# A change to a kernel

A Trainium2 kernel in Tile. Each change is traced through the code before it is run; then its result is given, and at the end why.

## The inputs

From the reference program:

~~~python
D_MODEL = 1024
BATCH = 1
SEQ = 512
DEPTH = 2
N_A_LAYERS = DEPTH // 2
N_B_LAYERS = DEPTH - N_A_LAYERS
N_DENSE_FFN = (DEPTH + 1) // 2
N_MOE_FFN = DEPTH // 2
S5_GROUP = 16
S5_GROUPS = D_MODEL // S5_GROUP
S5_STATE = 64
S5_DT_MIN = 1e-3
S5_DT_MAX = 1e-1
MLA_HEADS = 8
QK_NOPE = 128
QK_ROPE = 64
V_DIM = 128
Q_LORA = 256
KV_LORA = 128
ROPE_THETA = 10000.0
Q_BLOCK = 128
FFN_DIM = 2816
N_EXPERTS = 8
TOP_K = 2
EXPERT_DIM = 3584
ROUTE_BLOCK = 128
ALPHA = (2.0 * DEPTH) ** 0.25
BETA = (8.0 * DEPTH) ** -0.25
LN_EPS = 1e-5
RMS_EPS = 1e-6
kernel_name = 'yoco_s5_mla_moe_deepnorm'
~~~

The reference program's inputs, by name, type and shape:

~~~text
x: float32 [1, 512, 1024]
s5_lam_re: float32 [1, 64, 64]
s5_lam_im: float32 [1, 64, 64]
s5_log_step: float32 [1, 64]
s5_b_re: float32 [1, 64, 64, 16]
s5_b_im: float32 [1, 64, 64, 16]
s5_c_re: float32 [1, 64, 16, 64]
s5_c_im: float32 [1, 64, 16, 64]
s5_d: float32 [1, 1024]
s5_w_glu: float32 [1, 1024, 2048]
mla_q_w_a: float32 [1, 1024, 256]
mla_q_norm: float32 [1, 256]
mla_q_w_b: float32 [1, 256, 1536]
mla_o_w: float32 [1, 1024, 1024]
kv_w_a: float32 [1024, 192]
kv_norm: float32 [128]
kv_w_b: float32 [128, 2048]
ffn_w_in: float32 [1, 1024, 5632]
ffn_w_out: float32 [1, 2816, 1024]
moe_router: float32 [1, 1024, 8]
moe_w_in: float32 [1, 8, 1024, 7168]
moe_w_out: float32 [1, 8, 3584, 1024]
ln_g: float32 [2, 2, 1024]
ln_b: float32 [2, 2, 1024]
~~~

## The kernel

This version passes the check below. Parts that the changes do not touch are left out, as marked.

~~~python
import math
from contextlib import ExitStack
import concourse.bass as bass
import concourse.tile as tile
from concourse import mybir
F = mybir.dt.float32
R = mybir.dt.float32r
H = mybir.dt.float16
I32 = mybir.dt.int32
AF = mybir.ActivationFunctionType
OP = mybir.AluOpType
AX = mybir.AxisListType
D = 1024
KD = 8
SEQ = 512
TT = 4
G, NP, GC = 64, 64, 16
# ... lines 18 to 25 left out
NCH = ED // CH
# ... lines 27 to 44 left out
    def __getitem__(self, key):
        k = key[1]
        if isinstance(k, slice):
            return self.t[k.start // 4][(key[0], slice(k.start % 4, k.start % 4 + k.stop - k.start)) + key[2:]]
        return self.t[k // 4][(key[0], k % 4) + key[2:]]
class Stream:
    def __init__(self, k, chunks):
        self.k, self.chunks = k, chunks
        self.raw, self.out = {}, {}
        self.loaded = self.split = 0
    def load(self, upto):
        while self.loaded < min(upto, len(self.chunks)):
            i = self.loaded
            dst = self.k.big.tile([128, 2048], F, name="raw", tag="r8", bufs=6)
            for ap, lo, hi, view in self.chunks[i]:
                d = dst[:, lo:hi]
                self.k.nc.sync.dma_start(view(d) if view else d, ap)
            self.raw[i] = dst
            self.loaded += 1
    def convert(self, upto, alloc=None, eng=None, scale=None):
        nc = self.k.nc
        eng = eng or nc.vector
        while self.split < min(upto, len(self.chunks)):
            i = self.split
            self.load(i + 1)
            n = max(c[2] for c in self.chunks[i])
            raw = self.raw.pop(i)[:, :n]
            if alloc:
                hi, lo = (t[:, :n] for t in alloc())
            else:
                w = self.k.wp.tile([128, 2, 2048], R, name="wf", tag="wf", bufs=2)
                hi, lo = w[:, 0, :n], w[:, 1, :n]
            parts = len(scale) if scale else 1
            for j in range(parts):
                c = slice(j * n // parts, (j + 1) * n // parts)
                if scale:
                    nc.scalar.activation(hi[:, c], raw[:, c], AF.Copy, scale=scale[j])
                    nc.vector.scalar_tensor_tensor(lo[:, c], raw[:, c], scale[j], hi[:, c].bitcast(F), op0=OP.mult,
                                                   op1=OP.subtract)
                else:
                    nc.scalar.activation(hi[:, c], raw[:, c], AF.Copy)
                    eng.tensor_sub(lo[:, c], raw[:, c], hi[:, c].bitcast(F))
            self.out[i] = (hi, lo)
            self.split += 1
    def get(self, i, ahead=True):
        self.convert(i + (2 if ahead else 1))
        self.load(i + 4)
        return self.out.pop(i)
class Kernel:
    def __init__(self, tc, A, out, dev=None):
        self.tc, self.nc, self.A, self.out = tc, tc.nc, A, out
        self.dev = dev or {}
        self.pools = []
    def pool(self, name, side, **kw):
        p = self.tc.alloc_tile_pool(name=name, bufs=1, side=side, **kw)
        self.pools.append(p)
        return p
# ... lines 102 to 105 left out
    def dump(self, name, ap):
        if name in self.dev.get("dump", {}):
            self.nc.sync.dma_start(self.dev["dump"][name], ap)
    def consts(self):
# ... lines 110 to 113 left out
        self.ident = p.tile([128, 128], F, name="ident")
        nc.vector.tensor_scalar(self.ident, jp, 0.0, None, op0=OP.is_equal)
        self.identr = p.tile([128, 128], R, name="identr")
        nc.vector.tensor_scalar(self.identr, jp, 0.0, None, op0=OP.is_equal)
# ... lines 118 to 121 left out
        self.before = p.tile([128, 128], H, name="before")
        nc.vector.tensor_scalar(self.before, jp, 0.0, None, op0=OP.is_gt)
# ... lines 124 to 128 left out
    def rsqrt(self, vs, mul, add):
# ... lines 130 to 136 left out
        for _ in range(3):
            if n == 1:
                for v, h, y, t in w:
                    V.scalar_tensor_tensor(t, y, y, h, op0=OP.mult, op1=OP.mult)
            else:
                for v, h, y, t in w:
                    V.tensor_mul(t, y, y)
                for v, h, y, t in w:
                    V.tensor_mul(t, t, h)
# ... lines 146 to 156 stand in the diff
        m = self.ln_sq(x, sums)
        yield
        self.ln_norm([m])
        yield
        self.ln_gb(x)
        yield
    def ln_sq(self, x, sums):
# ... lines 164 to 166 left out
        if sums.shape[1] == 2:
            V.tensor_scalar(nm, sums[:, 0:1], sums[:, 1:2], -1.0 / D, op0=OP.add, op1=OP.mult)
        else:
            V.tensor_reduce(nm, sums, axis=AX.X, op=OP.add)
            V.tensor_scalar(nm, nm, -1.0 / D, None, op0=OP.mult)
# ... lines 172 to 174 left out
    def ln_norm(self, ms):
        nc = self.nc
        rs = self.rsqrt([ss for _, _, ss in ms], 1.0 / D, 1e-5)
        nbs = [self.small([128, 1], "ln_nb") for _ in ms]
        for (x, nm, ss), r, nb in zip(ms, rs, nbs):
            nc.vector.tensor_mul(nb, nm, r)
        for (x, nm, ss), r, nb in zip(ms, rs, nbs):
            nc.scalar.activation(x, x, AF.Identity, scale=r, bias=nb)
    def ln_gb(self, x, cut=LNS):
        nc = self.nc
        g, b = self.gb[:, 0], self.gb[:, 1]
        for eng, c in ((nc.vector, slice(0, cut)), (nc.gpsimd, slice(cut, D))):
            eng.tensor_mul(x[:, c], x[:, c], g[:, c])
            eng.tensor_add(x[:, c], x[:, c], b[:, c])
    def bank(self, name="ps"):
        return self.ps.tile([128, 512], F, name=name, tag="ps", bufs=8)
    def transpose_tt(self, src, tt):
        nc = self.nc
        for hf in range(2):
            p = self.bank()
            for i in range(4):
                k = hf * 4 + i
                nc.tensor.transpose(p[:, i * 128:(i + 1) * 128], src[:, k * 128:(k + 1) * 128], self.ident)
            pv = p.rearrange("p (k t) -> p k t", k=4)
            hi = self.xh[:, hf * 4:hf * 4 + 4, tt * 128:(tt + 1) * 128]
            nc.scalar.activation(hi, pv, AF.Copy)
            nc.vector.tensor_sub(self.xl[:, hf * 4:hf * 4 + 4, tt * 128:(tt + 1) * 128], pv, hi.bitcast(F))
    def mm3(self, out, lh, ll, rh, rl, first, last, **kw):
        mm = self.nc.tensor.matmul
        mm(out, lh, rh, start=first, stop=False, **kw)
        mm(out, lh, rl, start=False, stop=False, **kw)
        mm(out, ll, rh, start=False, stop=last, **kw)
    def glu_chunks(self):
        w = self.A["s5_w_glu"][0].rearrange("(k g r c) (v n) -> k r g c v n", k=4, r=2, c=GC, v=2)
        return [[(w[kp, r, :, :, v, q * 256:(q + 1) * 256], o + v * 256, o + (v + 1) * 256, None)
                 for kp in (k2, k2 + 1) for r in range(2) for v in range(2) for o in ((kp - k2) * 1024 + r * 512,)]
                for q in range(4) for k2 in (0, 2)]
    def glu_mms(self, acc, tt, kp, w):
        ts = slice(tt * 128, (tt + 1) * 128)
        for j in range(2):
            k = 2 * kp + j
            o = k % 4 * 512
            self.mm3(acc, self.xh[:, k, ts], self.xl[:, k, ts], w[0][:, o:o + 512], w[1][:, o:o + 512], k == 0, k == KD - 1)
    def glu_quarter(self, q, st, before=None):
# ... lines 219 to 225 stand in the diff
                self.glu_mms(acc[tt], tt, kp, w)
                if kp == 3:
                    self.glu_evac(q, tt, acc[tt])
    def glu_last(self, st):
        ws = [st.get(6), st.get(7, False)]
        ln = []
        for tt in range(TT):
            acc = self.bank("glu")
            for kp in range(4):
                self.glu_mms(acc, tt, kp, ws[kp // 2])
            if tt == TT - 1:
                del ws
            self.glu_evac(3, tt, acc)
            ln.append(self.ln(self.X[:, tt], self.lsum[:, tt]))
            next(ln[tt])
            if tt:
                next(ln[tt - 1])
            if tt < TT - 1:
                next(ln[tt])
            if tt == 2:
                self.transpose_tt(self.X[:, 0], 0)
        first = [st.get(self.c_ffn, False)]
        next(ln[3])
        self.transpose_tt(self.X[:, 1], 1)
        next(ln[3])
        first.append(st.get(self.c_ffn + 1, False))
        return first
    def glu_evac(self, q, tt, acc):
        nc = self.nc
        sg = self.tp.tile([128, 256], F, name="glu_s", tag="glu_s", bufs=2)
        nc.scalar.activation(sg, acc[:, 256:], AF.Sigmoid)
        nc.vector.tensor_mul(sg, acc[:, :256], sg)
        x = self.X[:, tt, q * 256:(q + 1) * 256]
        nc.vector.scalar_tensor_tensor(x, x, ALPHA, sg, op0=OP.mult, op1=OP.add, accum_out=self.lsum[:, tt, q:q + 1])
    def ffn_chunks(self):
        w = self.A["ffn_w_in"][0].rearrange("(k p) (v f) -> p k v f", p=128, v=2)
        c = []
        for f in range(NF):
            c.append([(w[:, :, v, f * 128:(f + 1) * 128], v * 1024, (v + 1) * 1024,
                       lambda d: d.rearrange("p (k f) -> p k f", k=KD)) for v in range(2)])
        w = self.A["ffn_w_out"][0].rearrange("(f p) d -> p f d", p=128)
        for f in range(0, NF, 2):
            c.append([(w[:, f:f + 2], 0, 2048, lambda d: d.rearrange("p (f d) -> p f d", f=2))])
        return c
    def ffn_in(self, st, first):
        for f in range(2):
            self.ffn_f(f, first[f], 0, 256)
            self.transpose_tt(self.X[:, 2 + f], 2 + f)
        for f in range(2):
            self.ffn_f(f, first[f], 256, 512)
        first.clear()
        for f in range(2, NF):
            self.ffn_f(f, st.get(self.c_ffn + f), 0, 512)
    def ffn_f(self, f, w, t0, t1):
        nc = self.nc
        wh, wl = w
        n = t1 - t0
        pg, pu = self.bank()[:, :n], self.bank()[:, :n]
        for v, p in enumerate((pg, pu)):
            for k in range(KD):
                c = slice(v * 1024 + k * 128, v * 1024 + (k + 1) * 128)
                self.mm3(p, wh[:, c], wl[:, c], self.xh[:, k, t0:t1], self.xl[:, k, t0:t1], k == 0, k == KD - 1)
# ... lines 288 to 290 left out
        if f // 2 not in self.h:
            h = self.slot("ffh", low=f // 2 >= 9).rearrange("p (a f t) -> p a f t", a=2, f=2)
            self.h[f // 2] = (h[:, 0], h[:, 1])
        hh, hl = (h[:, f % 2, t0:t1] for h in self.h[f // 2])
        nc.scalar.activation(hh, sg, AF.Copy)
        nc.vector.tensor_sub(hl, sg, hh.bitcast(F))
    def slot(self, name, dtype=R, low=False):
        shape = [128, 4096 if dtype == H else 2048]
        if low:
            return self.sl.tile(shape, dtype, name=name, tag="s8", bufs=2)
        return self.sp.tile(shape, dtype, name=name, tag="s8", bufs=9)
    def ffn_out(self, st):
        nchunk = NF // 2
        acc = [[self.bank() for _ in range(2)] for _ in range(TT)]
        for c in range(nchunk - 2):
            w = st.get(self.c_ffn + NF + c)
            h = self.h.pop(c)
            for tt in range(TT):
                self.out_mms(acc[tt], h, tt, w, c == 0, False)
        w = [st.get(self.c_ffn + NF + c, c == nchunk - 2) for c in (nchunk - 2, nchunk - 1)]
        hs = [self.h.pop(c) for c in (nchunk - 2, nchunk - 1)]
        for tt in range(TT):
            for i in range(2):
                self.out_mms(acc[tt], hs[i], tt, w[i], False, i == 1)
            yield acc[tt]
    def out_mms(self, acc, a, tt, w, first, last):
        ts = slice(tt * 128, (tt + 1) * 128)
        for k in range(2):
            for hf in range(2):
                s = slice(k * D + hf * 512, k * D + (hf + 1) * 512)
                self.mm3(acc[hf], a[0][:, k, ts], a[1][:, k, ts], w[0][:, s], w[1][:, s], first and k == 0, last and k == 1)
    def residual(self, tt, acc):
        sums = self.small([128, 2], "res_s")
        for hf in range(2):
            x = self.X[:, tt, hf * 512:(hf + 1) * 512]
            self.nc.vector.scalar_tensor_tensor(x, x, ALPHA, acc[hf], op0=OP.mult, op1=OP.add,
                                                accum_out=sums[:, hf:hf + 1])
        return self.ln(self.X[:, tt], sums)
    def mla_chunks(self):
# ... lines 330 to 332 left out
        for kk in range(2):
            c.append([(wk[:, 4 * kk:4 * kk + 4], 0, 768, lambda d: d.rearrange("p (k n) -> p k n", k=4)),
                      (wq[:, 4 * kk:4 * kk + 4], 768, 1792, lambda d: d.rearrange("p (k n) -> p k n", k=4))])
        wb = self.A["mla_q_w_b"][0].rearrange("(k p) (h n) -> p k h n", p=128, n=192)
        c.append([(wb[:, k, :, 128:192], k * 512, (k + 1) * 512, lambda d: d.rearrange("p (h n) -> p h n", n=64))
                  for k in range(2)])
        c.append([(wb[:, k, :, 0:128], k * 1024, (k + 1) * 1024, lambda d: d.rearrange("p (h n) -> p h n", n=128))
                  for k in range(2)])
        w = self.A["kv_w_b"].rearrange("p (h v n) -> p h v n", h=HEADS, v=2)
        for v in range(2):
            c.append([(w[:, :, v], 0, 1024, lambda d: d.rearrange("p (h n) -> p h n", h=HEADS))])
        w = self.A["mla_o_w"][0].rearrange("(f p) d -> p f d", p=128)
        for f in range(0, HEADS, 2):
            c.append([(w[:, f:f + 2], 0, 2048, lambda d: d.rearrange("p (f d) -> p f d", f=2))])
        return c
    def mla_setup(self):
# ... lines 349 to 354 left out
        nc.sync.dma_start(self.gq[:, 0:2], bass.AP(tensor=q.tensor, offset=q.offset, ap=[[1, 128], [128, 2]]))
        kvn = self.A["kv_norm"]
        nc.sync.dma_start(self.gq[:, 2:3], bass.AP(tensor=kvn.tensor, offset=kvn.offset, ap=[[1, 128], [1, 1]]))
        nc.gpsimd.tensor_scalar(self.gq[:, 0:2], self.gq[:, 0:2], 1.0 / math.sqrt(192.0), None, op0=OP.mult)
        view = lambda t: t.rearrange("p (k t) -> p k t", k=4)
        self.ch, self.cl = view(self.slot("ch")), view(self.slot("cl"))
        self.qa = [view(self.slot("qa")) for _ in range(2)]
        self.nt = self.slot("nt", F)
        self.rq = [self.slot("rq", F, low=True) for _ in range(2)]
    def mla_a(self, tt, wa):
        nc = self.nc
        p = self.bank()
        ts = slice(tt * 128, (tt + 1) * 128)
        for k in range(KD):
            for c0, c1, n, base in ((0, 192, 192, 0), (192, 448, 256, 768)):
                wh, wl = wa[k // 4]
                o = base + (k % 4) * n
                self.mm3(p[:, c0:c1], self.xh[:, k, ts], self.xl[:, k, ts], wh[:, o:o + n], wl[:, o:o + n],
# ... lines 373 to 377 left out
        nc.scalar.activation(self.junk[:, :128], p[:, :128], AF.Square, scale=128.0 ** -0.5, accum_out=ss[:, 0:1])
        nc.scalar.activation(self.junk[:, :256], p[:, 192:448], AF.Square, scale=1.0 / 16.0, accum_out=ss[:, 1:2])
        nc.scalar.activation(kr[:, 0], p[:, 128:192].rearrange("p (v n) -> p v n", v=2), AF.Copy)
# ... lines 381 to 385 left out
        cos = self.cs[:, tt, 0, None, :].to_broadcast([128, 2, 32])
        sw = bass.AP(tensor=k2.tensor, offset=k2.offset + 32, ap=[k2.ap[0], [-32, 2], [1, 32]])
# ... lines 388 to 393 left out
    def mla_a2(self, tt, n4):
        nc = self.nc
        ts = slice(tt * 128, (tt + 1) * 128)
        p = self.bank()
        for i in range(4):
            nc.tensor.transpose(p[:, i * 128:(i + 1) * 128], n4[:, i * 128:(i + 1) * 128], self.ident)
        pv = p.rearrange("p (k t) -> p k t", k=4)
        nc.scalar.activation(self.ch[:, :, ts], pv, AF.Copy)
        nc.vector.tensor_sub(self.cl[:, :, ts], pv, self.ch[:, :, ts].bitcast(F))
    def mla_rope_q(self, tt, w):
        nc = self.nc
        wh, wl = w
        ts = slice(tt * 128, (tt + 1) * 128)
        p = self.bank()
        for k in range(2):
            self.mm3(p, self.ch[:, k, ts], self.cl[:, k, ts], wh[:, k * 512:(k + 1) * 512],
                     wl[:, k * 512:(k + 1) * 512], k == 0, k == 1)
# ... lines 411 to 415 left out
        cos = self.cs[:, tt, 0, None, :].to_broadcast([128, 2, 32])[:, None].to_broadcast([128, HEADS, 2, 32])
        sin = self.cs[:, tt, 1:3][:, None].to_broadcast([128, HEADS, 2, 32])
        sw = bass.AP(tensor=p4.tensor, offset=p4.offset + 32, ap=[p4.ap[0], [64, HEADS], [-32, 2], [1, 32]])
# ... lines 419 to 422 left out
        nc.scalar.activation(qs[:, :, 0].bitcast(R), q3, AF.Copy)
        P.tensor_sub(qs[:, :, 1], q3, qs[:, :, 0])
    def mla_rope_t(self, tt):
        nc = self.nc
        ts = slice(tt * 128, (tt + 1) * 128)
        for hf in range(2):
            pt = self.bank()
            for i in range(4):
                o = 1024 + (hf * 4 + i) * 128
                nc.tensor.transpose(pt[:, i * 128:(i + 1) * 128], self.rq[tt % 2][:, o:o + 128], self.ident)
            nc.scalar.activation(self.qa[hf][:, :, ts], pt.rearrange("p (h t) -> p h t", h=4), AF.Copy)
    def mla_v(self, hg, dst, w):
        nc = self.nc
        vh, vl = (d.rearrange("p (t n) -> p t n", t=TT) for d in dst)
        hs = slice(hg * 512, hg * 512 + 512)
        for tt in range(TT):
            ts = slice(tt * 128, (tt + 1) * 128)
            p = self.bank()
            self.mm3(p, self.ch[:, 2, ts], self.cl[:, 2, ts], w[0][:, hs], w[1][:, hs], True, True)
            nc.scalar.activation(vh[:, tt], p, AF.Copy)
            nc.vector.tensor_sub(vl[:, tt], p, vh[:, tt].bitcast(F))
        self.v[hg] = (vh, vl)
    def mla_qk(self, h, wq, wk):
        nc = self.nc
        out = self.slot("qk").rearrange("p (a t) -> p a t", a=4)
        p = [self.bank() for _ in range(2)]
# ... lines 449 to 453 left out
        for i in range(2):
            nc.scalar.activation(out[:, 2 * i], p[i], AF.Copy)
            nc.vector.tensor_sub(out[:, 2 * i + 1], p[i], out[:, 2 * i].bitcast(F))
        return out
    def mla_scores(self, h, qb, qk):
# ... lines 459 to 461 left out
        p = self.bank()
        mm = nc.tensor.matmul
        qa = self.qa[h // 4][:, h % 4, qs]
        self.mm3(p[:, :n], qk[:, 0, qs], qk[:, 1, qs], qk[:, 2, :n], qk[:, 3, :n], True, False)
        mm(p[:, qs], self.identr, self.maskr, start=False, stop=False, skip_group_check=True)
        mm(p[:, :n], qa, self.ch[:, 3, :n], start=False, stop=False)
        mm(p[:, :n], qa, self.cl[:, 3, :n], start=False, stop=True)
        return p
    def mla_soft(self, qb, p):
# ... lines 471 to 473 left out
        nc.vector.tensor_reduce(nm, p[:, :n], axis=AX.X, op=OP.max, negate=True)
# ... lines 475 to 481 left out
        if qb == 3:
            nc.scalar.activation(e, e, AF.Copy, scale=r)
        elif qb == 2:
            nc.vector.tensor_scalar(e, e, r, None, op0=OP.mult)
        else:
            nc.gpsimd.tensor_mul(e, e, r.to_broadcast([128, n]))
        yield False
    def mla_pt(self, qb):
        nc = self.nc
        p = self.bank()
        for kb in range(qb + 1):
            ks = slice(kb * 128, (kb + 1) * 128)
            nc.tensor.transpose(p[:, ks], self.e[qb][:, ks], self.ident)
# ... lines 495 to 497 left out
        nc.scalar.activation(hi, pv, AF.Copy)
        return lambda: nc.vector.tensor_sub(lo, pv, hi.bitcast(F))
    def mla_pv(self, h):
        nc = self.nc
        vh, vl = self.v[h // 4]
        hs = slice((h % 4) * 128, (h % 4 + 1) * 128)
        ph, pl = (t.rearrange("p (k t) -> p k t", k=4) for t in self.pt)
        p = self.bank()
        mm = nc.tensor.matmul
        mm(p, vh[:, 0, hs], ph[:, 0], start=True, stop=False)
        for kb in range(1, 4):
            s = slice(kb * 128, 512)
            self.mm3(p[:, s], vh[:, kb, hs], vl[:, kb, hs], ph[:, kb, s], pl[:, kb, s], False, False,
                     skip_group_check=True)
        mm(p, vh[:, 0, hs], pl[:, 0], start=False, stop=False)
        mm(p, vl[:, 0, hs], ph[:, 0], start=False, stop=True)
        nc.scalar.activation(self.xh[:, h], p, AF.Copy)
        nc.vector.tensor_sub(self.xl[:, h], p, self.xh[:, h].bitcast(F))
    def mla(self, st):
        nc = self.nc
        c0 = self.c_mla
        X = self.X
        ln = []
        for tt, acc in enumerate(self.ffn_out(st)):
            ln.append(self.residual(tt, acc))
            next(ln[tt])
            if tt:
                next(ln[tt - 1])
            next(ln[tt])
            if tt in (0, 1):
                st.convert(c0 + 1 + tt, alloc=lambda: (self.slot("wah"), self.slot("wal")), eng=nc.gpsimd)
            if tt == 2:
                self.transpose_tt(X[:, 0], 0)
        self.tp.release()
        self.mla_setup()
        wa = [st.out.pop(c0 + i) for i in range(2)]
        self.transpose_tt(X[:, 1], 1)
        next(ln[3])
        self.load_gb(1, 0)
# ... lines 537 to 539 left out
        def a2(tt):
            self.mla_a2(tt, n4.pop(tt))
        a(0)
        self.transpose_tt(X[:, 2], 2)
        a(1)
        st.convert(c0 + 3, scale=[self.gq[:, k:k + 1] for k in range(2)])
        wr = st.out.pop(c0 + 2)
        a2(0)
        self.transpose_tt(X[:, 3], 3)
# ... lines 549 to 553 left out
        self.dump("x2", X)
        st.convert(c0 + 4, scale=[self.gq[:, k:k + 1] for k in range(2)])
        wq = st.out.pop(c0 + 3)
# ... lines 557 to 561 left out
        st.load(c0 + 6)
        def halves(low):
            t = self.slot("wkv", low=low)
            return t[:, :1024], t[:, 1024:]
        skv = [self.gq[:, 2:3]]
        st.convert(c0 + 5, alloc=lambda: halves(False), scale=skv)
        st.convert(c0 + 6, alloc=lambda: halves(False), scale=skv)
        wk, wv = st.out.pop(c0 + 4), st.out.pop(c0 + 5)
# ... lines 570 to 572 left out
        del wr
# ... lines 574 to 577 left out
        self.mla_v(0, [self.big.tile([128, 2048], R, name="v0", tag="r8", bufs=6) for _ in range(2)], wv)
        self.mla_v(1, [self.slot("v1") for _ in range(2)], wv)
        del wv
        self.mla_rope_t(3)
        self.rq = None
        self.pt = [self.slot("pt", low=True) for _ in range(2)]
        ep = self.pool("softmax", "left")
        self.e = [ep.tile([128, (qb + 1) * 128], F, name=f"e{qb}") for qb in range(TT)]
        st.load(c0 + 8)
        soft = []
        for h in range(HEADS + 1):
            if h == HEADS:
                wq = wk = qk = self.qa = self.ch = self.cl = None
            for qb in range(TT):
                if h:
                    low = self.mla_pt(qb)
                soft = [m for m in soft if next(m)]
                if h:
                    low()
                if h < HEADS:
                    soft.append(self.mla_soft(qb, self.mla_scores(h, qb, qk)))
                    next(soft[-1])
# ... lines 600 to 621 left out
        for tt in range(TT):
# ... lines 623 to 630 left out
            ln = self.residual(tt, acc)
# ... lines 632 to 721 left out
        for tt in range(TT):
# ... lines 723 to 751 left out
        for tt in range(TT):
# ... lines 753 to 808 left out
        for tt in range(TT):
# ... lines 810 to 857 left out
    def moe_conv(self, i, part):
# ... lines 859 to 861 left out
        raw = self.mraw.pop((i, part))
# ... lines 863 to 869 left out
        nc.scalar.activation(hi, raw, AF.Copy, scale=WS)
        self.mlo.append((3 * i + part, lo, raw, hi))
    def moe_lo(self):
        if self.mlo:
            n, lo, raw, hi = self.mlo.pop(0)
# ... lines 875 to 888 left out
        sg = self.hp.tile([128, max(CAPS)], F, name="hs", tag="hs", bufs=3)[:, :cap]
# ... lines 890 to 897 left out
    def moe_out(self, i):
# ... lines 899 to 906 left out
        for ft in range(2):
            hh, hl = self.mh.pop((i, ft))
            first, last = c == 0 and ft == 0, c == NCH - 1 and ft == 1
# ... lines 910 to 955 left out
        for tt in range(TT):
# ... lines 957 to 963 left out
        for tt in range(TT):
# ... lines 965 to 972 left out
        for _ in range(2):
# ... lines 974 to 976 left out
    def moe(self, late):
# ... lines 978 to 995 left out
        at = [0] * len(PLAN)
        rows = []
# ... lines 998 to 1073 left out
        for tt in range(TT):
# ... lines 1075 to 1084 left out
    def general(self, flag):
# ... lines 1086 to 1089 left out
        with tc.If(reg > 0):
# ... lines 1091 to 1100 left out
            for e in range(NE):
                wi = self.A["moe_w_in"][0, e].rearrange("(k p) (v f) -> p k v f", p=128, v=2)
                wo = self.A["moe_w_out"][0, e].rearrange("(f p) d -> p f d", p=128)
                with tc.For_i(0, ED // 128, 1) as f:
# ... lines 1105 to 1108 left out
                    nc.sync.dma_start(w2, wo[:, bass.ds(f, 1)].rearrange("p o d -> p (o d)"))
                    b = [ps.tile([128, 512], F, name="gp", tag="gp", bufs=6) for _ in range(2)]
# ... lines 1111 to 1123 left out
            for tt in range(TT):
                sums = self.small([128, 1], "fin_s")
                V.tensor_reduce(sums, acc[:, tt], axis=AX.X, op=OP.add)
                list(self.ln(acc[:, tt], sums))
# ... lines 1128 to 1130 left out
    def s5_loads(self):
        nc = self.nc
        A = self.A
        p = self.r2
        self.b = p.tile([128, 2, 32, GC], F, name="b")
        self.prm_in = p.tile([96, 128], F, name="prm_in")
        self.ls = p.tile([96, 2], F, name="ls")
        pair = lambda a: a[0].rearrange("(g r) p -> g (r p)", r=2)
        nc.sync.dma_start(self.ls[64:96], A["s5_log_step"][0].rearrange("(g r) -> g r", r=2))
        nc.scalar.dma_start(self.prm_in[0:32], pair(A["s5_lam_re"]))
        nc.sync.dma_start(self.prm_in[32:64], pair(A["s5_lam_im"]))
# ... lines 1142 to 1145 left out
        self.bz = self.big.tile([128, 2 * 16 * 64 + GC], F, name="s5_bz", tag="r8", bufs=6)
        nc.gpsimd.memset(self.bz, 0.0)
        self.cin = self.big.tile([128, 2048], F, name="cin", tag="r8", bufs=6).rearrange(
            "q (i k r p) -> q i k r p", i=2, k=8, r=2)
        for i, n in enumerate(("s5_c_re", "s5_c_im")):
            src = A[n][0].rearrange("g c p -> (g c) p").rearrange("(k q) p -> q k p", q=128)
            for r in range(2):
                nc.sync.dma_start(self.cin[:, i, :, r], src)
        x = A["x"][0].rearrange("(j t) d -> j t d", t=L)
        self.xj = []
        for q in range(2):
# ... lines 1157 to 1159 left out
            self.xj.append(t)
    def s5_tile(self, name, shape=(128, 32), dtype=F):
        return self.r2.tile(list(shape), dtype, name="s5_" + name)
    def s5_params(self):
        nc = self.nc
        V = nc.vector
        T = self.s5_tile
        MAGIC = 12582912.0
        V.tensor_copy(self.prm_in[64:96].rearrange("p (r s) -> p r s", r=2),
                      self.ls[64:96, :, None].to_broadcast([32, 2, 64]))
        ps = self.bank()
        nc.tensor.transpose(ps[:, :96], self.prm_in, self.ident[:96, :96])
        prm = T("prm", (128, 3, 32))
        V.tensor_copy(prm, ps[:, :96].rearrange("p (a g) -> p a g", a=3))
        lr, li, ls = prm[:, 0], prm[:, 1], prm[:, 2]
        def expm1(x, nm):
            c, n, r, q, s, e = (T(nm + str(i)) for i in range(6))
# ... lines 1177 to 1190 left out
        th = T("th")
        V.tensor_mul(th, li, dt)
        k = T("k")
# ... lines 1194 to 1198 left out
        w = self.w = T("w", (128, 4, 32))
        sh = T("sh")
        nc.scalar.activation(w[:, 2], th, AF.Sin)
        nc.scalar.activation(sh, th, AF.Sin, scale=0.5)
        a = T("a")
        V.tensor_mul(a, lr, dt)
        em1, mag = expm1(a, "em")
        cm1 = T("cm1")
# ... lines 1207 to 1209 left out
        P = self.pw = self.r1.tile([128, 3, 4, 32], F, name="s5_pw")
        m1 = T("m1")
# ... lines 1212 to 1215 left out
        t = T("t", (128, 2, 32))
        den = T("den", (128, 2, 32))
# ... lines 1218 to 1220 left out
        f = T("f", (128, 4, 32))
# ... lines 1222 to 1231 left out
        for i in range(3):
# ... lines 1233 to 1238 left out
            V.tensor_scalar(P[:, i, 1::2], P[:, i, 2, None, :].to_broadcast([128, 2, 32]), -1.0, None, op0=OP.mult)
        self.bb = self.r3.tile([128, 2, 32, GC], F, name="s5_bb")
        self.cmul(V, self.bb, self.b, f, 0, 32)
    def s5_phases(self, mag):
# ... lines 1243 to 1246 left out
        for i in range(9):
# ... lines 1248 to 1254 left out
            if i == 3:
# ... lines 1256 to 1258 left out
                P.tensor_mul(c[:, 3, 0:3:2], c[:, 3, 0:3:2], t[:, 0, None, :].to_broadcast([128, 2, 32]))
# ... lines 1260 to 1266 left out
    def s5_decay(self):
        self.dec = self.big.tile([128, 32, NJ], F, name="dec", tag="r8", bufs=6)
        self.nc.scalar.activation(self.dec, self.m8[:, :, None].to_broadcast([128, 32, NJ]), AF.Copy)
        self.nc.vector.memset(self.dec[:, :, 0:1], 0.0)
    def s5_e(self, eng, h):
        E = self.big.tile([128, 2, 16, NJ], F, name="s5_E", tag="r8", bufs=6)
        eng.memset(E[:, 0, :, 0:1], 1.0)
        eng.memset(E[:, 1, :, 0:1], 0.0)
        for i in range(6):
            n = 1 << i
            self.cmul(eng, E[:, :, :, n:2 * n], E[:, :, :, 0:n], self.wp2[:, 3 + i, :, h * 16:h * 16 + 16], 0, 16)
        return E
    def cmul(self, eng, dst, x, cf, g0, g1, conj=False):
# ... lines 1280 to 1283 left out
        nm = "s5_ctv" if eng is self.nc.vector else "s5_ctp"
        for g in range(g0, g1, step):
# ... lines 1286 to 1290 left out
            eng.tensor_mul(t, self.swap(xs), ci[:, :, s, None].to_broadcast(sh))
            eng.tensor_mul(dst[:, :, s], xs, cr[:, :, s].to_broadcast(sh))
            eng.tensor_add(dst[:, :, s], dst[:, :, s], t)
    @staticmethod
    def swap(x):
        return bass.AP(tensor=x.tensor, offset=x.offset + x.ap[1][0], ap=[x.ap[0], [-x.ap[1][0], 2]] + list(x.ap[2:]))
    def s5_u(self):
        nc = self.nc
        xg = self.big.tile([128, 2048], F, name="s5_xg", tag="r8", bufs=6)[:NJ]
        xg = xg.rearrange("j (v g t c) -> j v g t c", v=2, t=L, c=GC)
        def copy(b):
            nc.scalar.activation(xg[:, b % 2], self.xj[b // 4][:, :, b % 4 * 128:(b % 4 + 1) * 128].rearrange(
                "j t (g c) -> j g t c", c=GC), AF.Copy)
# ... lines 1304 to 1307 left out
        for b in range(8):
# ... lines 1309 to 1311 left out
            p = self.bank()
            for i in range(8):
                nc.tensor.transpose(p[:, i * 64:(i + 1) * 64], x[:, i].rearrange("j t c -> j (t c)"), self.ident[:64, :64])
            nc.scalar.activation(self.U[:, b * 8:(b + 1) * 8], p.rearrange("p (g j) -> p g j", g=8), AF.Copy)
    def s5_a(self, eng, h):
        A = self.wp.tile([128, 2, 16, L * GC], F, name="s5_A", tag="wf", bufs=2)
        at = lambda t0, t1: A[:, :, :, t0 * GC:t1 * GC]
        hs = slice(h * 16, h * 16 + 16)
        pw = lambda i: self.pw[:, i, :, hs]
        self.cmul(eng, at(7, 8), self.bb[:, :, hs], pw(0), 0, 16)
        self.cmul(eng, at(6, 7), at(7, 8), pw(0), 0, 16)
        self.cmul(eng, at(4, 6), at(6, 8), pw(1), 0, 16)
        self.cmul(eng, at(0, 4), at(4, 8), pw(2), 0, 16)
        return A
    def s5_in(self, h, A, E):
# ... lines 1327 to 1330 left out
        def trans(b, hh):
            p = self.bank()
            at = self.r3.tile([128, 2, 2, 128], F, name="s5_at", tag="s5_at", bufs=2)
            for i in range(2):
                for part in range(2):
                    o = (2 * i + part) * 128
                    nc.tensor.transpose(p[:, o:o + 128], A[:, part, b * 4 + hh * 2 + i], self.ident)
            nc.scalar.activation(at.rearrange("p i a s -> p (i a s)"), p, AF.Copy)
            return at
        nxt = trans(0, 0)
        for b in range(4):
            q = self.bank()
            for hh in range(2):
# ... lines 1344 to 1346 left out
                for i in range(2):
                    g = (h * 16 + b * 4 + hh * 2 + i) * 2
                    for part in range(2):
                        o = ((hh * 2 + i) * 2 + part) * 64
                        for par in range(2):
                            rows = slice(par * 64, par * 64 + 64)
                            nc.tensor.matmul(q[rows, o:o + 64], at[:, i, part, rows], self.U[:, g + par],
# ... lines 1354 to 1357 left out
    def turn(self, dst, x, E, back):
# ... lines 1359 to 1362 left out
        V.tensor_mul(t, self.swap(x), E[:, 1, None].to_broadcast(sh))
        V.tensor_mul(dst, x, E[:, 0, None].to_broadcast(sh))
        for part in range(2):
            op = V.tensor_add if back == (part == 0) else V.tensor_sub
            op(dst[:, part], dst[:, part], t[:, part])
    def s5_scan(self, h, E):
        V = self.nc.vector
        hs = slice(h * 16, h * 16 + 16)
        dec = self.dec[:, hs].rearrange("p g j -> p (g j)")
        for part in range(2):
            s = self.S[:, part, hs].rearrange("p g j -> p (g j)")
# ... lines 1374 to 1377 left out
    def s5_c(self):
        nc = self.nc
        for part in range(2):
            for hf in range(2):
                p = self.bank()
                for k in range(4):
                    nc.tensor.transpose(p[:, k * 128:(k + 1) * 128],
                                        self.cin[:, part, hf * 4 + k].rearrange("q r p -> q (r p)"), self.ident)
                pv = p.rearrange("p (k g r c) -> p (k g) r c", k=4, g=4, r=2)
                for par in range(2):
                    rows = slice(par * 64, par * 64 + 64)
                    nc.scalar.activation(self.O[rows, part, hf * 16:hf * 16 + 16, 0:GC], pv[rows, :, par], AF.Copy,
                                         scale=-1.0 if part else 1.0)
    def s5_o(self, eng, h):
        hs = slice(h * 16, h * 16 + 16)
        ot = lambda l0, l1: self.O[:, :, hs, l0 * GC:l1 * GC]
        for i, n in enumerate((1, 2, 4)):
            self.cmul(eng, ot(n, 2 * n), ot(0, n), self.pw[:, i, :, hs], 0, 16, conj=True)
    def s5_dd(self):
        V = self.nc.vector
        p = self.r2
        eye = p.tile([128, 2 * GC], F, name="s5_eye")
        V.tensor_reduce(eye, self.ident.rearrange("p (q c) -> p c q", q=4), axis=AX.X, op=OP.add)
        dr = p.tile([8, 2, 4, 2, GC], F, name="s5_dr")
        d4 = self.d8.rearrange("k (v q c) -> k v q c", v=2, c=GC)
        ps = self.bank()
        for v in range(2):
            V.tensor_copy(dr[:, v], d4[:, v, :, None].to_broadcast([8, 4, 2, GC]))
            self.nc.tensor.transpose(ps[:, v * 8:v * 8 + 8], dr[:, v].rearrange("k q s c -> k (q s c)"), self.ident[:8, :8])
        self.dd = self.r3.tile([128, 2, 8, 2 * GC], F, name="s5_dd")
# ... lines 1408 to 1423 stand in the diff
            for k in range(4):
                c = slice(k * 128, (k + 1) * 128)
                o = [b[w * 64:w * 64 + 64, c] for w in range(2)]
                prs = [k * 4 + v * 2 + w for w in range(2)]
                O = [self.O[:, :, h * 16 + pr] for pr in prs]
                own, late = ([[self.bz[:, part * 1024 + pr * 64 + sh:part * 1024 + pr * 64 + sh + 64]
                               for part in range(2)] for pr in prs] for sh in (GC, 0))
                for w in range(2):
                    mm(o[w], own[w][0], O[w][:, 0], start=True, stop=False, tile_position=(0, w * 64))
                mm(b[:, k * 128:k * 128 + 2 * GC], self.ident, self.dd[:, v, h * 4 + k], start=False, stop=False,
                   skip_group_check=True)
                for part in range(2):
                    for w in range(2):
                        mm(o[w][:, GC:], late[w][part], O[w][:, part, :128 - GC], start=False, stop=False,
                           tile_position=(0, w * 64), skip_group_check=True)
                for w in range(2):
                    mm(o[w], own[w][1], O[w][:, 1], start=False, stop=True, tile_position=(0, w * 64))
# ... lines 1441 to 1449 stand in the diff
        y = self.r1.tile([128, L, 2, 4, GC], F, name="s5_y", tag="s5_y", bufs=2)
        T = self.T[dp // 2]
        halves = [slice(par * 64, par * 64 + 64) for par in range(2)]
        for i in range(2):
            dt = 2 * dp + i
            p = self.bank()
            for q in range(4):
                pr = dt * 4 + q
                c = slice(q * 128, (q + 1) * 128)
                for par, rows in enumerate(halves):
                    mm(p[rows, c], self.U[:, 2 * pr + par], T[:, (q % 2 * 2 + par) * 8 + q // 2 * 4 + dt % 4], start=True, stop=False,
                       tile_position=(0, par * 64))
                for part in range(2):
                    for par, rows in enumerate(halves):
                        mm(p[rows, c], self.S[rows, part, pr, 0:NJ], self.O[rows, part, pr], start=False,
                           stop=part == 1, tile_position=(par * 64, par * 64))
# ... lines 1466 to 1468 left out
    def s5_xt(self, h):
        for x, n in ((self.xh, "xh"), (self.xl, "xl")):
            x.t[h] = self.big.tile([128, 4, 512], R, name=n, tag="r8", bufs=6)
    def s5_act(self, dp):
        nc = self.nc
        y = self.ydt.pop(dp)
        for t0 in (0, 4):
            p = self.bank()
            for t in range(4):
                nc.tensor.transpose(p[:, t * 128:(t + 1) * 128], y[:, t0 + t].rearrange("j i q c -> j (i q c)"), self.ident)
            pv = p.rearrange("p (t r j) -> p r t j", t=4, r=2)
            hi, lo = (x[:, 2 * dp:2 * dp + 2].rearrange("p r (j t) -> p r t j", t=L)[:, :, t0:t0 + 4]
                      for x in (self.xh, self.xl))
            nc.scalar.activation(hi, pv, AF.Copy)
            nc.vector.tensor_sub(lo, pv, hi.bitcast(F))
    def run(self):
        nc, tc = self.nc, self.tc
        phases = self.dev.get("phases", "all")
        self.consts()
        dram = self.pool("scratch", None, space=bass.MemoryType.DRAM)
        self.Y = dram.tile([SLOTS, D], F, name="Y")
        psA = self.ps = self.pool("psA", None, space=bass.MemoryType.PSUM)
        self.wp = self.pool("w", "right")
        self.big = self.pool("big", "left")
        if phases != "moe":
            V = nc.vector
            self.r1 = self.pool("s5_1", "right")
            self.U = self.r1.tile([128, G, NJ], F, name="s5_U")
            self.S = self.r1.tile([128, 2, 32, NJ], F, name="s5_S")
            self.O = self.r1.tile([128, 2, 32, L * GC], F, name="s5_O")
            self.r3 = self.pool("s5_3", "right")
            self.r2 = self.pool("s5_2", "right")
            self.T, self.ydt = {}, {}
            self.s5_loads()
            self.s5_dd()
            self.s5_params()
            self.s5_c()
            self.cin = None
            self.s5_u()
# ... lines 1508 to 1513 stand in the diff
            self.s5_decay()
# ... lines 1515 to 1539 stand in the diff
            self.X = self.pool("x", "left").tile([128, TT, D], F, name="X")
            nc.sync.dma_start(self.X, self.A["x"][0].rearrange("(t p) d -> p t d", p=128))
            self.gbp = self.pool("gb", "left")
            self.tp = self.pool("glu_t", "left")
            self.lsum = self.small([128, TT, 4], "lsum", bufs=1)
            def before(kp):
                if kp == 2:
                    self.s5_y(2)
# ... lines 1548 to 1557 stand in the diff
            for q in range(1, 3):
                self.glu_quarter(q, st)
            self.ffn_in(st, self.glu_last(st))
            self.dump("x1", self.X)
            self.load_gb(0, 1)
            self.mla(st)
            del st
            self.x3t = None
            self.sp.release()
        else:
            self.X = self.pool("x", "left").tile([128, TT, D], F, name="X")
            self.gbp = self.pool("gb", "left")
# ... lines 1570 to 1572 left out
            nc.gpsimd.dma_start(self.X, self.A["x3"].rearrange("(t p) d -> p t d", p=128))
# ... lines 1574 to 1585 left out
        self.load_gb(1, 1)
# ... lines 1587 to 1591 left out
        self.pg = self.pool("psG", None, space=bass.MemoryType.PSUM)
        self.py = self.pool("psY", None, space=bass.MemoryType.PSUM)
# ... lines 1594 to 1634 left out
~~~

## The check

Each version is built for the chip and then run in the instruction-level simulator with its race detector on. The run must end, and the outputs must be finite and agree with the reference within bounds. A version can fail by a data race, a semaphore race, a deadlock, NaN or inf, wrong values, a read of memory that it has not written, or a refusal by the build. The simulator fills memory that was never written with NaN and refuses most reads of bytes that still belong to an earlier tile. Tile gives a tile its slot at its first write; tiles of one tag take their slots in the order in which the code first writes them, while other ready work may be reordered; a deadlock over slots is found when the kernel is built.

## Change 1, to the kernel above

~~~diff
--- before.py
+++ after.py
@@ -146,11 +146,11 @@
             for v, h, y, t in w:
                 V.scalar_tensor_tensor(y, t, 1.5, y, op0=OP.add, op1=OP.mult)
         return [y for v, h, y, t in w]
-    def load_gb(self, layer, which):
+    def load_gb(self, layer, which, eng=None):
         g = self.gbp.tile([128, 2, D], F, name="gb", tag="gb", bufs=1)
         for i, n in enumerate(("ln_g", "ln_b")):
             src = self.A[n][layer, which]
-            self.nc.gpsimd.dma_start(g[:, i], bass.AP(tensor=src.tensor, offset=src.offset, ap=[[0, 128], [1, D]]))
+            (eng or self.nc.gpsimd).dma_start(g[:, i], bass.AP(tensor=src.tensor, offset=src.offset, ap=[[0, 128], [1, D]]))
         self.gb = g
         self.junk = self.gbp.tile([128, D], mybir.dt.bfloat16, name="junk", tag="junk", bufs=1)
     def ln(self, x, sums):
@@ -219,7 +219,7 @@
         acc = [self.bank("glu") for _ in range(TT)]
         for kp in range(4):
             if kp % 2 == 0:
-                w = st.get(2 * q + kp // 2)
+                w = st.get(2 * q + kp // 2, not before)
             if before:
                 before(kp)
             for tt in range(TT):
@@ -1408,16 +1408,19 @@
         sh = [128, 2, 8, 2 * GC]
         dq = ps[:, :16].rearrange("p (v k) -> p v k", v=2)
         V.tensor_tensor(self.dd, dq[:, :, :, None].to_broadcast(sh), eye[:, None, None, :].to_broadcast(sh), op=OP.mult)
-    def s5_k(self, h):
-        nc = self.nc
-        mm = nc.tensor.matmul
+    def s5_bz(self, h):
         hs = slice(h * 16, h * 16 + 16)
-        T = self.r1.tile([128, 32, 128], F, name="s5_T", tag="s5_T", bufs=1)
-        nc.scalar.activation(T, self.ident[:, None, :].to_broadcast([128, 32, 128]), AF.Copy, scale=0.0)
         for par in range(2):
             rows = slice(par * 64, par * 64 + 64)
-            nc.scalar.activation(self.bz[rows, GC:].rearrange("p (a g s c) -> p a g s c", a=2, s=4, c=GC)[:, :, :, 2 * par],
-                                 self.bb[rows, :, hs], AF.Copy)
+            self.nc.scalar.activation(self.bz[rows, GC:].rearrange("p (a g s c) -> p a g s c", a=2, s=4, c=GC)[:, :, :, 2 * par],
+                                      self.bb[rows, :, hs], AF.Copy)
+    def s5_t(self, h):
+        self.T[h] = self.r1.tile([128, 32, 128], F, name="s5_T", tag="s5_T", bufs=1)
+        return self.T[h]
+    def s5_k(self, h):
+        nc = self.nc
+        mm = nc.tensor.matmul
+        T = self.T[h]
         K = self.big.tile([128, 2, 4, 128], F, name="s5_K", tag="r8", bufs=6)
         for v in range(2):
             b = self.bank()
@@ -1441,9 +1444,8 @@
             nc.scalar.activation(K[:, v], b.rearrange("p (k n) -> p k n", k=4), AF.Copy)
         for t in range(0, 128, 32):
             for w in range(4):
-                nc.sync.dma_start(T[t:t + 32, w * 8:w * 8 + 8, t:],
+                (nc.gpsimd if h and w == 3 else nc.sync).dma_start(T[t:t + 32, w * 8:w * 8 + 8, t:],
                                   K[w * 32:w * 32 + 32, :, :, :128 - t].rearrange("p a b n -> p (a b) n"))
-        self.T[h] = T
     def s5_y(self, dp):
         nc = self.nc
         mm = nc.tensor.matmul
@@ -1508,6 +1510,8 @@
             E = [self.s5_e(nc.gpsimd, h) for h in range(2)]
             self.s5_o(V, 0)
             A0 = self.s5_a(V, 0)
+            nc.scalar.activation(self.s5_t(0), self.ident[:, None, :].to_broadcast([128, 32, 128]), AF.Copy, scale=0.0)
+            self.s5_bz(0)
             self.s5_k(0)
             self.s5_in(0, A0, E[0])
             del A0
@@ -1515,25 +1519,28 @@
             self.s5_scan(0, E[0])
             E[0] = None
             A1 = self.s5_a(nc.gpsimd, 1)
+            self.s5_bz(1)
             self.r2.release()
             self.c_ffn = 8
             self.c_mla = 8 + NF + NF // 2
             st = Stream(self, self.glu_chunks() + self.ffn_chunks() + self.mla_chunks())
             st.load(1)
+            st.convert(1, eng=nc.gpsimd)
             self.s5_y(0)
             self.s5_o(V, 1)
             self.s5_y(1)
             self.T.clear()
+            nc.gpsimd.memset(self.s5_t(1), 0.0)
             self.xh, self.xl = Halves(None, None), Halves(None, None)
             self.s5_xt(0)
             self.s5_act(0)
+            self.s5_act(1)
             self.s5_in(1, A1, E[1])
             del A1
+            self.s5_k(1)
+            self.bz = None
             self.s5_scan(1, E[1])
             E = self.dec = None
-            self.s5_act(1)
-            self.s5_k(1)
-            self.bz = None
             st.load(2)
             self.r3.release()
             self.s5_xt(1)
@@ -1548,10 +1555,12 @@
                     self.s5_y(3)
                 if kp >= 2:
                     self.s5_act(kp)
+                if kp == 3:
+                    st.convert(3)
             self.glu_quarter(0, st, before)
             self.T = None
             self.r1.release()
-            self.load_gb(0, 0)
+            self.load_gb(0, 0, nc.sync)
             self.sl = self.pool("s8_low", "right")
             self.sp = self.pool("s8", "right")
             self.h = {}
~~~

### Trace

1. Hunks in order.
- H1 `load_gb`: new `eng` argument picks the DMA queue; tile `gb`, bufs=1.
- H2 `glu_quarter`: `st.get(..., not before)`, so quarter 0 no longer converts ahead; tags `wf` (bufs=2) and `r8` (bufs=6).
- H3: `s5_k` is split into `s5_bz` (writes `bz`), `s5_t` (allocates `s5_T`, bufs=1) and `s5_k`.
- H4: for h=1, w=3 the K→T DMAs go to gpsimd; `self.T[h] = T` is removed.
- H5: T0 zeroing and `s5_bz(0)` stand before `s5_k(0)`.
- H6: `s5_bz(1)` moves early; `st.convert(1, eng=nc.gpsimd)` is added; T1 is zeroed by `gpsimd.memset`; `s5_act(1)` moves before `s5_in(1)`; `s5_k(1)` moves before `s5_scan(1)`.
- H7: `st.convert(3)` at kp==3; `load_gb(0, 0, nc.sync)`.

2. H1 and the last line of H7. The DMA copies fp32 from DRAM to SBUF with no cast. The source is `[[0, 128], [1, D]]`, a broadcast with 128 outermost. The Trainium skill, DMA page, ties only cast and accumulate to the GpSimd queue and allows a repeating source. The transfer is legal on `nc.sync`.

3. H3 to H5, names. `s5_t(0)` sets `self.T[0]` before `s5_k(0)` reads it. `self.T.clear()` precedes `s5_t(1)`, which precedes `s5_k(1)`. `s5_y(2)` and `s5_y(3)` read `T[1]`, which is set.
The T1 slot is freed after `s5_y(1)`, which is written earlier. The memset covers all of [128,32,128], so the columns below t that the DMAs skip hold 0. GpSimd memset on SBUF is legal. The gpsimd DMAs are SBUF to SBUF with no cast, and the dependency tracking orders them after the memset and the K copies.

4. `s5_bz(1)`. It rewrites the same `s = 2*par` positions that `s5_bz(0)` wrote. It follows `s5_k(0)`, the last reader of the h=0 content, and no reader of `bz` lies between it and `s5_k(1)`. `bb` is in `r3`, still live. The values are unchanged.

5. Moved `s5_k(1)` and `s5_act(1)`. `s5_k(1)` reads O half 1, and `s5_o(V, 1)` comes earlier. `s5_act(1)` pops `ydt[1]`, made by `s5_y(1)` above it, and writes k=2,3 in `x.t[0]`, allocated by `s5_xt(0)`. Data order holds.

6. `wf` slots in the S5 phase. `s5_a` allocates A with `tag="wf", bufs=2` in `self.wp`, the tag that `convert` uses. Of these tiles, the first-write order is A0, A1, w0 (new), then w1.
A0 is released after `s5_in(0)`, so w0 takes its slot while A1 holds the other. A1 is released after `s5_in(1)`. w1 is first written inside `glu_quarter(0)`, later than that. Two tiles are live at most.

7. `wf` slots in quarter 0, by hand.
- kp=0: `get(0, False)` calls `convert(1)`, a no-op with split=1; `load(4)`; pop w0.
- kp=1: w0 is still in use.
- kp=2: `get(1, False)` converts chunk 1 into A1's old slot; `load(5)`. w0's last reader was kp=1.
- kp=3: `convert(3)` makes w2 in w0's slot, which is free.
- q=1, kp=0: `get(2, True)` converts chunk 3, which needs w1's slot. Its readers, the kp=2 and kp=3 matmuls of q=0, are written earlier.
From there the sequence is the old one, and `out.pop(i)` always finds its chunk.

8. `r8` slots, bufs=6, around H6. Before the change, the tiles live at `s5_xt(0)` were `bz`, E1, `dec`, raw0, xh0 and xl0, which is 6. raw0 then stayed until quarter 0. K1 came after the scan had freed E1 and `dec`.
Does the moved `s5_k(1)` now need a seventh slot? At its K write the live tiles are `bz`, E1, `dec`, xh0 and xl0, which is 5. raw0 is popped by `st.convert(1)`, whose reads need only A0's `wf` slot, freed per step 6. K1 is the sixth.
E0, K0, `cin` and `xg` have their last printed readers earlier. The `xj` allocation is left out; its printed reader is `s5_u`, also earlier. `turn`'s temporary `t` (lines 1359 to 1362) and the callers in `s5_in` and `s5_scan` are left out, so its tag is not shown.
If `t` were `r8`, the old `s5_in(1)` would have needed 7 slots against raw0, so the passing count excludes that for `s5_in`. For `s5_scan(1)`, `bz` and K1 are released by work that does not depend on the scan.

9. `r8` after the scan. Allocation order is raw1, xh1, xl1, raw2, raw3, then raw4.
`bz`, K1, E1 and `dec` all free, leaving xh0 and xl0. raw1, xh1, xl1 and raw2 make 6. raw3, from `load(4)` at kp=0, is the seventh. It must wait for raw1, which is now read only at kp=2 by `get(1, False)`.
In the old code `get(0)` ran `convert(2)` and freed raw0 and raw1 before `load(4)`. Is there now a cycle?

10. The wait on raw3. Converting chunk 1 needs raw1 loaded, A1's `wf` slot, ScalarE and VectorE. None of these depends on raw3, and raw1 is written before raw3 in tag order. raw1 frees and raw3 lands.
Of the other sync-queue DMAs, the T DMAs and the X load are written earlier, and raw1's release does not need `gb`.

11. raw4 and onward. `load(5)` at kp=2 gives raw4. Live tiles are xh0, xl0, xh1, xl1, raw2 and raw3, so raw4 waits for raw2. raw2 is freed by `convert(3)`, which needs w0's slot, freed after the kp=1 matmuls. Those need only xh0, xl0 and w0.
xh1 and xl1 are first written by `s5_act(2)` at kp=2, while the raw2 and raw3 loads are written at kp=0. The first-write order of the tag is therefore raw1, raw2, raw3, raw4 (`get(1)` precedes `before(2)`), xh1, xl1. This corrects the order used in step 9.

12. Recount in first-write order. Held tiles are xh0 and xl0, then raw1, raw2, raw3 and raw4, which is 6. raw1 frees through `convert(2)` and xh1 takes that slot.
xl1 needs another. raw2 frees through `convert(3)`, written after `s5_act(2)` and `s5_act(3)`. Its needs are raw2, w0's slot, a ScalarE copy and a VectorE subtraction. w2 follows w1 in `wf` order, and w1 is already written. None of this needs xl1.
The scheduler can place the conversion ahead of the waiting `tensor_sub` into xl1. w0's readers, kp=0 and kp=1, use k=0..3 only. No cycle forms. The old code had the same six, with raw2 converted at kp=2, ahead of `s5_act(2)`.

13. PSUM. The four `glu` accumulators and the banks for `s5_y` and `s5_act` keep their counts under bufs=8. `eng.tensor_sub` on GpSimd reads SBUF only, the form that `mla` already calls.

14. Weighing. No operand is illegal, no read precedes its write, and values are unchanged. The riskiest access is the first write of xl1 in `s5_act(2)`, which waits for raw2's slot while the freeing `st.convert(3)` is written later. It closes because that conversion depends only on w0's release after kp=1 and is ready work that may be reordered. The forecast is a pass, with a slot deadlock as the residual risk.

Verdict before the run: it passes the check (chance of passing: 66 in 100).

### Result

The version deadlocked.

~~~text
DeadlockException: Deadlock detected!
Tile xl_1223 (needed by I-1430, InstTensorTensor from kernel.py::1485) is waiting for a slot of tag 'r8' of pool 'big' (bufs=6); all of that tag's slots are held by raw_1240, raw_1249, raw_1309, xh_1222, xh_922, xl_923.
If the tiles on a line above must be live at the same time, raise bufs= for their tag or give some of them another tag.
  line 1640, in kernel: with tile.TileContext(nc) as tc:
~~~

## Trying a fix

The message says that `xl_1223`, first written by the `tensor_sub` of `s5_act(2)`, finds all six `r8` slots held. The halves are `xh_922`, `xl_923` and `xh_1222`. The raws `raw_1240`, `raw_1249` and `raw_1309` are chunks 2, 3 and 4: `get(0, False)` loads the first two, `get(1, False)` the third. In written order `xl_1223` is therefore the seventh tile. What comes too late is `st.convert(3)` at `kp == 3`: it alone frees chunk 2, and it stands behind the blocked write; step 12's reordering did not save it. The old `get(1)` converted chunk 2 before `s5_act(2)`. A repair must free that raw before `xl_1223` is written. Moving this one conversion to `kp == 2` suffices and keeps `not before` and the other moves.

~~~diff
--- before.py
+++ after.py
@@ -1554,8 +1554,7 @@
                     self.s5_y(2)
                     self.s5_y(3)
+                    st.convert(3)
                 if kp >= 2:
                     self.s5_act(kp)
-                if kp == 3:
-                    st.convert(3)
             self.glu_quarter(0, st, before)
             self.T = None
~~~

With chunk 2 converted before `s5_act(2)`, the raws of chunks 3 and 4 and the four halves make exactly six. The conversion needs the `wf` slot of w0, whose readers at `kp` 0 and 1 are written earlier and read only `xh_922` and `xl_923`. No space is added. The residual risk is a second fault hidden by this one, such as a slot wait near the moved `s5_k(1)` or later; a pass is likely. Chance of passing: 85 in 100.

The patched version passed the check.

The run confirms that freeing chunk 2's raw tile ahead of `s5_act(2)` is enough; the patched version was not run on a chip. The try's "must" is too strong: by the same count, loading chunk 4 only after `st.convert(3)` would also leave a slot for `xl_1223`. It does not show why the later conversion was not reordered. The patch cures the fault for the check. It gives up only the late place of `st.convert(3)`, after `s5_act(3)`; the conversion now comes before both `s5_act(2)` and `s5_act(3)`.

## Why change 1 failed

The message states the deciding rule: tiles of one tag that are live together must fit its `bufs`. Inside `tc.manual_schedule()`, in which `body` runs this kernel, each engine issues its instructions in the order written, so a release written later on the engine of the waiting write is not taken first.

The last read of chunk 2's raw tile, `eng.tensor_sub`, is on VectorE, as is the waiting `tensor_sub`. That is likely why it was not taken first; the message does not name the pair. Before the change, converting one chunk ahead in `get` paid for the unchanged `self.load(i + 4)`.

On a chip. The build stops while the instructions are being ordered, so no program exists and nothing reaches a chip.

The trace in hindsight. Step 12 reached the exact place: "xl1 needs another. raw2 frees through `convert(3)`, written after `s5_act(2)`". It then closed with "The scheduler can place the conversion ahead of the waiting `tensor_sub` into xl1." That was assumed from the permission to reorder ready work, which is no guarantee, and "No cycle forms" rested on it.

The printed code also showed that `convert` defaults to `nc.vector`, so the releasing read is a later instruction on the engine of the waiting one. The step even noted that the old code converted raw2 before `s5_act(2)`, which was the protection that the change removed and that the patched version restores. Its "same six" is false: the old code had already released raw1 and raw2 there, so it held xh0, xl0, raw3 and raw4 with two slots free for xh1 and xl1.

Step 9 and the first half of step 11 counted xh1 and xl1 too early; the second half of step 11 corrected the order, and its order is right. At kp=0 raw3 is the fifth holder, so it does not wait for raw1 as steps 9 and 10 say. raw4 does not wait for raw2 either. Step 14 repeated the assumption and ranked the deadlock as residual.

To carry over. When a change delays the consumer of a prefetched tile but keeps the prefetch depth, count the tag's holders in written order at each first write. Inside `tc.manual_schedule()`, as here, if the count exceeds `bufs` and the only release is written later than the waiting write on the same engine, expect a slot deadlock and do not rely on reordering; a release on another engine is no guarantee either.
